# A change to a kernel

A Trainium2 kernel in raw Bass. Each change is traced through the code before it is run; then its result is given, and at the end why.

## The inputs

From the reference program:

~~~python
D_MODEL = 1024
BATCH = 1
SEQ = 1024
DEPTH = 1
GRID_W = 64
CTX_LEN = 256
HEAD_DIM = 64
A_HEADS = 8
A_KV_HEADS = 2
A_WINDOW = 128
A_BLOCK = 128
B_HEADS = 8
NA_MAX_KH = 8
NA_KW = 16
NA_ROW_BLOCK = 2
A_WIDTH = A_HEADS * HEAD_DIM
A_KV_WIDTH = A_KV_HEADS * HEAD_DIM
B_WIDTH = B_HEADS * HEAD_DIM
MIX_WIDTH = A_WIDTH + B_WIDTH
IN_COLS = A_WIDTH + 2 * A_KV_WIDTH + 3 * B_WIDTH
FFN_HIDDEN = -(-8 * D_MODEL // (3 * 256)) * 256
N_MOD = 6
ROPE_BASE = 10000.0
EPS = 1e-6
CHUNK = 64
D_MIX = D_MODEL
D_A = D_MIX // 2
D_B = D_MIX - D_A
A_HEADS_2 = 4
A_HEAD_DIM = D_A // A_HEADS_2
B_HEADS_2 = 4
B_DK = D_B // 2
B_DV = D_B
B_HEAD_K = B_DK // B_HEADS_2
B_HEAD_V = B_DV // B_HEADS_2
B_GATE_RANK = 16
B_GATE_TAU = 16.0
D_FF = 4 * D_MODEL
D_IN = 2 * D_A + 2 * B_DK + 2 * B_DV + B_GATE_RANK
_drawn_inputs = setup_inputs
def setup_inputs(seed=0):
    out = dict(first_inputs(seed))
    for name, value in second_inputs(seed + 1).items():
        if name != "x":
            out[name + "_2"] = value
    return out
def setup_inputs(seed=0):
    import zlib
    import numpy as np
    out = dict(_drawn_inputs(seed))
    spreads = {}
    factors = {'norm1_g': 4.218,
     'qn_a': 8.0,
     'kn_a': 8.0,
     'sink_a': 8.0,
     'qn_b': 8.0,
     'kn_b': 8.0,
     'rpb_b': 8.0,
     'on_a': 3.521,
     'on_b': 3.519,
     'norm2_g': 2.826,
     'gmlp_ln_g_2': 19.262,
     'gmlp_ln_b_2': 45.446,
     'gla_out_g_2': 10.122,
     'gmlp_bs_2': 8.0,
     'gmlp_out_g_2': 6.361,
     'post_mix_g_2': 2.957,
     'pre_ff_g_2': 2.773,
     'post_ff_g_2': 3.1}
    for name, (base, spread) in spreads.items():
        noise = np.random.default_rng([zlib.crc32(name.encode()), seed]).standard_normal(out[name].shape)
        drawn = base * np.exp(spread * noise) if base else spread * noise
        out[name] = __import__('jax').numpy.asarray(drawn.astype(out[name].dtype))
    for name, factor in factors.items():
        out[name] = (out[name] * factor).astype(out[name].dtype)
    return out
~~~

## The kernel

This version passes the check below. Parts that the changes do not touch are left out, as marked.

~~~python
from contextlib import ExitStack
import numpy as np
import concourse.bass as bass
from concourse import mybir
F32 = mybir.dt.float32
F32R = mybir.dt.float32r
ALU = mybir.AluOpType
ACT = mybir.ActivationFunctionType
AX_X = mybir.AxisListType.X
ds = bass.ds
P = 128
D = 1024
S = 1024
CTX = 256
NT = S // P
NC = CTX // P
KT = D // P
HD = 64
A_KV = 128
AW = 512
KVW = A_KV + AW
GRID = 64
PN = 256
# ... lines 24 to 38 left out
def program(nc, t, out):
    BASE, TOP = 16512, 229344
    place = [BASE]
    def at(name, shape, dt, offset):
        return nc.alloc_sbuf_tensor_at(name, [P] + shape, dt, offset=offset)
# ... lines 44 to 65 left out
    junk = at("junk", [D], mybir.dt.bfloat16, region(2 * D))
# ... lines 67 to 76 left out
    stage = at("stage", [2048], F32, ring)
    stage_2 = at("stage_2", [2048], F32, nat + NT * D * 4 + 10 * KVW * 4 + 16384)
    w_hi = at("w_hi", [2, 2048], F32R, ring + 8192)
    w_lo = at("w_lo", [2, 2048], F32R, ring + 8192 * 3)
    ht_hi = at("ht_hi", [KT, S], F32R, ht)
    ht_lo = at("ht_lo", [KT, S], F32R, ht + 32768)
# ... lines 83 to 90 left out
    k_off = nat + NT * D * 4
# ... lines 92 to 131 left out
    with ctx:
        ps = ctx.enter_context(nc.psum_tensor("ps", [P, 8, 512], F32))
        def sem(name):
            return ctx.enter_context(nc.semaphore(name))
# ... lines 136 to 150 left out
        w_landed, w_landed_2, w_hi_done, w_lo_done = sem("w_landed"), sem("w_landed_2"), sem("w_hi_done"), sem("w_lo_done")
        ss_done, ms_done, rs_done = sem("ss_done"), sem("ms_done"), sem("rs_done")
        xn_done, tr_done, th_done, tl_done = sem("xn_done"), sem("tr_done"), sem("th_done"), sem("tl_done")
        dense_done, dense_evac = sem("dense_done"), sem("dense_evac")
# ... lines 155 to 168 left out
        P_X, P_O = 0, 9
        P_Z = P_O + 6
        P_M = P_Z + 10
        T_X, T_C, T_O, T_Z, T_M = 0, 8, 10, 18, 26
        def panel_of(w, col):
            return w[0].rearrange("(k p) n -> p k n", p=P)[:, :, col:col + PN] if isinstance(col, int) else \
                w[0].rearrange("(k p) n -> p k n", p=P)[:, :, ds(col, PN)]
# ... lines 176 to 179 left out
        def in_piece(buffer):
            return buffer[:, :].rearrange("p (k n) -> p k n", k=4)
# ... lines 182 to 185 left out
        def load_weights(sp, p, source, dst=None):
            if isinstance(p, int) and p in SECOND:
                if p > 1:
                    sp.wait_ge(w_lo_done, p)
                sp.dma_start(stage_2[:, :].rearrange("p (k n) -> p k n", k=4 if dst is None else KT), source).then_inc(w_landed_2, 16)
                return
            if not isinstance(p, int) or p > 0:
                sp.wait_ge(w_lo_done, p)
            sp.dma_start(stage_up() if dst is None else dst, source).then_inc(w_landed, 16)
# ... lines 195 to 205 left out
        def mod_bias(sp, h):
            for g in range(4):
                col = 2 * D * (1 + h) + 512 * g
                sp.dma_start(mod_row[32 * g:32 * g + 1, :], t["b_mod"][0:1, col:col + 512]).then_inc(modb_in, 16)
        def mod_store(sp, h):
            sp.wait_ge(modx_row, 4 * (h + 1))
            flat = mod_dram.rearrange("a b -> (a b)")
            for g in range(4):
                col = 2 * D * h + 512 * g
# ... lines 215 to 248 left out
        def norm_tile(pool, j, before, width, groups=1):
# ... lines 250 to 275 left out
        def turn_tile(pe, j, b, before, bank0=4, step=2):
# ... lines 277 to 285 left out
        def turned_hi(act, j, b, before, bank0=4, at=0, step=2):
# ... lines 287 to 289 left out
        def turned_lo(dve, j, b, before, bank0=4, at=0, step=2):
            dve.wait_ge(th_done, before - T_O + j + 1)
            dve.tensor_tensor(tile_cols(ht_lo, j + at), turned(b, bank0, step), tile_cols(ht_hi, j + at).bitcast(F32), ALU.subtract).then_inc(tl_done, 1)
        def norms_pool(pool, n, before, width, groups=1):
# ... lines 294 to 345 left out
        def split_hi(act, p, slot, used=None):
            act.wait_ge(*weights_landed(p))
            if used is None and p >= 2:
                used = panel_used(p - 2)
            if used is not None:
                act.wait_ge(*used)
            act.activation(w_hi[:, slot, :], staged(p)[:, :], ACT.Copy).then_inc(w_hi_done, 1)
# ... lines 353 to 355 left out
        def rows_pe(pe, p, slot, tiles, tiles_before, d0, lag=4, at=0, bank_of=None, weights=None):
            pe.wait_ge(w_lo_done, p + 1)
            views = [w[:, :] for w in weights] if weights else [w[:, slot, :] for w in (w_hi, w_lo)]
            wh, wl = (w.rearrange("p (k n) -> p k n", k=KT) for w in views)
            for j in range(tiles):
                pe.wait_ge(tl_done, tiles_before + j + 1)
                if not isinstance(d0, int) or d0 + j >= lag:
                    pe.wait_ge(dense_evac, d0 + j + 1 - lag)
                bank = (bank_of or bank_of_row)(j)
                for k in range(KT):
                    a, b = (x[:, k, (at + j) * P:(at + j + 1) * P] for x in (ht_hi, ht_lo))
                    pe.matmul(bank, a, wh[:, k, :], start=(k == 0), stop=False)
                    pe.matmul(bank, a, wl[:, k, :], start=False, stop=False)
                    mm = pe.matmul(bank, b, wh[:, k, :], start=False, stop=(k == KT - 1))
                mm.then_inc(dense_done, 1)
                yield j
# ... lines 372 to 375 left out
        X_WIDE = [("q", 0), ("q", AW), ("k", A_KV), ("v", A_KV)]
# ... lines 377 to 380 left out
        D_WIDE = [0, 8, 16, 36]
# ... lines 382 to 392 left out
        def piece_weights(w, part):
            slot = (P_X + (0, 2, 4, 7)[w] + part) % 2
            return (x[:, slot, :].rearrange("p (k n) -> p k n", k=4) for x in (w_hi, w_lo))
        def first_pe(pe):
            for i in range(4):
# ... lines 398 to 402 left out
                for part in range(2):
                    if i == 0:
                        pe.wait_ge(w_lo_done, P_X + part + 1)
                    wh, wl = piece_weights(0, part)
# ... lines 407 to 421 left out
        def wide_pe(pe, w):
            p, d0, half_tile = P_X + (0, 2, 4, 7)[w], D_WIDE[w], 0
            for group in X_GROUPS[w]:
                for part in range(2):
                    if group == X_GROUPS[w][0]:
                        pe.wait_ge(w_lo_done, p + part + 1)
                    wh, wl = piece_weights(w, part)
# ... lines 429 to 445 left out
        def narrow_pe(pe):
            pe.wait_ge(w_lo_done, P_X + 7)
            wh, wl = (x[:, (P_X + 6) % 2, :].rearrange("p (k n) -> p k n", k=KT) for x in (w_hi, w_lo))
# ... lines 449 to 458 left out
        def wide_evict(act, w, j):
            kind, col = X_WIDE[w]
# ... lines 461 to 533 left out
        def head_rows(panel, tiles, t0):
            kind, col, width, _, _ = panel
# ... lines 536 to 610 left out
        def pool_gains(pool, panel, tiles, t0, n):
            kind, col, width, gain, turn = panel
# ... lines 613 to 656 left out
        def keys_pe(pe):
# ... lines 658 to 660 left out
            for j in range(10):
                if j >= 3:
                    pe.wait_ge(kt_lo, j - 2)
                for h in range(5):
                    col = A_KV + P * h if h < 4 else 0
# ... lines 666 to 698 left out
        A, B = 0, 1
# ... lines 700 to 819 left out
        def pe_values(pe, ph, i, n):
# ... lines 821 to 828 left out
            for c, (tile, rows) in enumerate(every):
                for j in range(2):
                    col = HD * j if ph == A else P * i + HD * j
# ... lines 832 to 1097 left out
        def out_scale(dve, j):
            dve.wait_ge(rs_done, T_O + j + 1)
            dve.wait_ge(tr_done, T_O + j - 1)
            dst, root = out_row[j % 2], [rstd[:, 2 * j + g:2 * j + g + 1] for g in range(2)]
# ... lines 1102 to 1252 left out
        LOOK = 5
# ... lines 1254 to 1256 left out
        def seven(tag, n, kinds, w_up, w_down, rows_at, t_at, act_at, s_at, side_at, tiny_at, first=None):
# ... lines 1258 to 1392 left out
            def slot(q):
# ... lines 1394 to 1578 left out
            U = [at(f"{tag}_u{c}", [512], F32, ht + 2048 * od[c]) for c in range(n)]
            V = [at(f"{tag}_v{c}", [512], F32, ht + 2048 * ev[c]) for c in range(n)]
            B = [at(f"{tag}_b{i}", [512], F32, x) for i, x in enumerate(side_at)]
# ... lines 1582 to 1596 left out
            def step_sp(sp, s):
# ... lines 1598 to 1609 left out
                if i == 0:
                    sp.wait_ge(f.made, f0.made + 7 * (Q - 1) + (P5 if c < 8 else P3) + 1)
                    dst, src = U[c], w_rows(c, 0, 0)
                elif i in (1, 4):
                    dst, src = B[s % LOOK], w_rows(c, 0, 1)
                elif i == 2:
                    dst, src = V[c], w_rows(c, 1, 1)
                elif i == 5:
                    dst, src = V[c], w_rows(c, 1, 0)
# ... lines 1619 to 1640 left out
            def t_sum(dve, s):
                i, c = s // n, s % n
                if i in (1, 2, 4, 5):
# ... lines 1644 to 1647 left out
                    x, y, dst = {1: (B[s % LOOK], U[c], U[c]), 2: (V[c], U[c], U[c]), 4: (V[c], B[s % LOOK], V[c]),
                                 5: (V[c], U[c], U[c])}[i]
                    dve.tensor_tensor(dst[:, :], x[:, :], y[:, :], ALU.subtract).then_inc(f.t_sum, 1)
# ... lines 1651 to 1672 left out
            def step_pe(pe, s):
# ... lines 1674 to 1679 left out
                for j in range(4):
# ... lines 1681 to 1685 left out
                    if c == n - 1:
                        mm.then_inc(f.bank_done, 1)
                if c < n - 1:
                    mm.then_inc(f.step_done, 1)
            def tail_pe(pe, j):
# ... lines 1691 to 1694 left out
                mm.then_inc(f.bank_done, 1)
            def y_part(tile, h):
                return y[:, tile, 512 * h:512 * (h + 1)]
            def copies_act(act, i):
# ... lines 1699 to 1702 left out
                for j in range(4):
                    act.wait_ge(f.bank_done, f0.bank_done + 4 * i + j + 1)
                    act.activation(y_part(j, 0) if i == 0 else y_part(4 + j, 1), down_bank(i, j), ACT.Copy).then_inc(f.y_copy, 1)
            def adds_dve(dve, i):
                for j in range(4):
                    y11, y12, y21, y22 = y_part(j, 0), y_part(j, 1), y_part(4 + j, 0), y_part(4 + j, 1)
                    dve.wait_ge(f.bank_done, f0.bank_done + 4 * i + j + 1)
# ... lines 1710 to 1752 left out
        def blocks_pe(pe, f, evac):
            pe.wait_ge(dense_evac, evac - 3)
# ... lines 1755 to 1757 left out
            pe.wait_ge(dense_evac, evac - 2)
# ... lines 1759 to 1763 left out
            pe.wait_ge(dense_evac, evac)
# ... lines 1765 to 1828 left out
        f1 = seven("swiglu", CH1, "gu", ("w_gate", "w_up"), "w_down", k_off, (nat, nat + 16384, k_off + 32768),
                   (k_off + 8192, k_off), k_off + 16384, units(ht, 14, 24, 26, 28, 30), head_gain_at)
        def first_weights_act(act, f, before, behind):
            act.wait_ge(dense_done, before)
# ... lines 1833 to 1856 left out
        def out_load(sp, x):
            sp.dma_start(in_piece(OUT_STAGE[x]), piece_of(t["w_out"], x)).then_inc(OUT_LANDED[x][0], 16)
        def out_split_hi(act, x):
            act.wait_ge(*OUT_LANDED[x])
            if x in OUT_FREE:
                act.wait_ge(dense_done, OUT_FREE[x])
            act.activation(out_w(x)[0], OUT_STAGE[x][:, :], ACT.Copy).then_inc(w_hi_done, 1)
        def out_split_lo(dve, x):
            dve.wait_ge(w_hi_done, P_O + x + 1)
            dve.tensor_tensor(out_w(x)[1], OUT_STAGE[x][:, :], out_w(x)[0].bitcast(F32), ALU.subtract).then_inc(w_lo_done, 1)
        def out_bank(h, i):
            return ps[:, 4 + i if h < 2 else i, :]
        def piece_products(pe, h, bank, rows, weights):
            part = OUT_PIECE[OUT_PART[h][0]][1]
            wh, wl = (w.rearrange("p (k n) -> p k n", k=4) for w in weights)
# ... lines 1872 to 1876 left out
            mm.then_inc(dense_done, 1)
        def out_tile(pe, h, i):
            x, first = OUT_PART[h]
            if i == 0:
                pe.wait_ge(w_lo_done, P_O + x + 1)
            if h == 2:
                pe.wait_ge(tl_done, T_O + NT)
            else:
                pe.wait_ge(tl_done, T_O + first + i + 1)
                if h in (4, 6):
                    pe.wait_ge(dense_evac, D_O + 2 * h + i - 3)
            piece_products(pe, h, out_bank(h, i), slice((first + i) * P, (first + i + 1) * P), out_w(x))
        def merge_sp(sp):
# ... lines 1890 to 1900 left out
            sp.wait_ge(w_lo_done, P_O + 2)
# ... lines 1902 to 1908 left out
            sp.wait_ge(w_lo_done, P_O + 4)
# ... lines 1910 to 1913 left out
            sp.wait_ge(w_lo_done, P_O + 5)
            f1.load(sp, 0)
            sp.wait_ge(w_lo_done, P_O + 6)
# ... lines 1917 to 1919 left out
        def merge_pool(pool):
# ... lines 1921 to 1927 left out
            pool.wait_ge(dense_done, D_O + 4)
# ... lines 1929 to 1948 left out
        def merge_act(act):
# ... lines 1950 to 1952 left out
            def row(j):
                act.wait_ge(dense_done, D_O + 16)
# ... lines 1955 to 1974 left out
            act.wait_ge(dense_done, D_O + 28)
# ... lines 1976 to 1981 left out
            act.wait_ge(dense_done, OUT_END)
            blocks_act(act, f1, (x1_stored, 16 * NT))
        def merge_dve(dve):
            def merge(g, i):
                cols, first = side_of(g)
                n, j = 4 * g + i, first + i
                dve.wait_ge(dense_done, D_O + 8 * g + 4 + i + 1)
# ... lines 1989 to 1992 left out
                dve.tensor_tensor(tmp[:, n % 2, :], out_bank(2 * g, i), mod_2[:, 0, cols], ALU.mult).then_inc(dense_evac, 1)
                dve.wait_ge(dense_evac, D_O + n + 1)
# ... lines 1995 to 2063 left out
        x1_in = [sem(f"x1_in{i}") for i in range(8)]
        g2_in, x2_step, x2_done, x2_last = sem("g2_in"), sem("x2_step"), sem("x2_done"), sem("x2_last")
# ... lines 2066 to 2082 left out
        def swiglu_sp(sp):
            f1.up_sp(sp)
            def beside(sp, s):
                if s == N1 + 1:
                    sp.dma_start(g2[:, :], mod_dram[3].partition_broadcast(P)).then_inc(g2_in, 16)
                    sp.dma_start(gain_z[:, :], t["pre_mix_g_2"][0].partition_broadcast(P)).then_inc(gz_in, 16)
# ... lines 2089 to 2110 left out
        def swiglu_act(act):
            def beside(act, s):
                if s == 3 * N1 + 4:
                    act.wait_ge(*weights_landed(P_Z))
                    act.activation(z0_hi[:, :], z0_raw[:, :], ACT.Copy).then_inc(w_hi_done, 1)
# ... lines 2116 to 2129 left out
        def swiglu_dve(dve):
# ... lines 2131 to 2139 left out
            def last(j):
                part, product = x2_part(8 + j)[2], x1_part[j]
                dve.wait_ge(f1.bank_done, 24 + j + 1)
# ... lines 2143 to 2146 left out
            def scaled(j):
                if j == 0:
                    dve.wait_ge(gz_in, 16)
                x2_ready(dve, j)
                scale_tile(dve, j, j % 2, T_Z, f1.y[:, j, :], gain_z[:, :])
            def beside(dve, s):
# ... lines 2153 to 2164 left out
                if s == 3 * N1 + 6:
                    dve.wait_ge(w_hi_done, P_Z + 1)
                    dve.tensor_tensor(z0_lo[:, :], z0_raw[:, :], z0_hi[:, :].bitcast(F32), ALU.subtract).then_inc(w_lo_done, 1)
# ... lines 2168 to 2171 left out
            turned_lo(dve, 0, 0, T_Z, 0)
            last(0)
            scaled(2)
            for j in range(1, NT):
                turned_lo(dve, j, j % 2, T_Z, 0)
                if j < 4:
                    last(j)
                if j + 2 < NT:
                    scaled(j + 2)
        VW = D // 2
        KW = D // 4
        RANK = 16
        LR = 2 * VW + 2 * KW + 2 * VW
        zu = at("zu", [NT, VW], F32, k_off)
# ... lines 2186 to 2207 stand in the diff
        gate_wb = at("gate_wb", [KW], F32, xnr + 4096)
        mix_c = at("mix_c", [MIXC], F32, xnr + 5120)
        bs_nat = at("bs_nat", [P], F32, xnr + 7232)
        neg_mean, v_sq, v_ms, v_rs, a_sq, a_ms, a_rs = (fixed(x, [NT]) for x in (
            "neg_mean", "v_sq", "v_ms", "v_rs", "a_sq", "a_ms", "a_rs"))
        GH = 4
        CH = 64
        NCH = S // CH
        RING_N = 6
        qe = at("qe", [NT, KW], F32, k_off + 32768)
        la = at("la", [NT, KW], F32, k_off + 16384)
        ke = at("ke", [NT, KW], F32, k_off + 24576)
        kd = at("kd", [NT, KW], F32, k_off + 40960)
        states = at("states", [2, RING_N, P], F32, k_off + 16384)
        scores = [at("scores0", [GH, P], F32, k_off + 49152), at("scores1", [GH, P], F32, k_off + 22528)]
        ws = at("ws", [GH, P], F32, hsq_at)
        ws_t = at("ws_t", [GH, P], F32, ws_t_at)
        qk_t = at("qk_t", [2, GH, P], F32, rope_at)
        grown = [at(f"grown{i}", [2 * KW], F32, rope_at + 2048 * i) for i in range(2)]
        to_end = [at("to_end0", [2 * KW], F32, k_off + 49152), at("to_end1", [2 * KW], F32, hsq_at)]
        cum_mat, rev_mat, bound_hi, bound_lo = (mix_c[:, i * P:(i + 1) * P] for i in range(4))
        chunk_mat = mix_c[:, 4 * P:MIXC]
        o_sq, o_ms, o_rs = (fixed(x, [NT, GH]) for x in ("o_sq", "o_ms", "o_rs"))
        dec = fixed("dec", [2, NCH])
        bs_t = fixed("bs_t", [GH])
        (mix_in, ws_zero, states_zero, gates_done, la_step, la_done, cum_done, rev_done, ecum_done, erev_done, qe_done, ke_done,
         kd_done, dec_done, dec_ready, wst_done, wst_evac, gm_done, gm_evac, asq_done,
         ars_step, a_done, tq_done, tq_evac, sc_step, upd_done, st_done, o_done, o_evac, ors_step, b_step,
         zg_done, b_done) = (sem(x) for x in (
             "mix_in", "ws_zero", "states_zero", "gates_done", "la_step", "la_done", "cum_done", "rev_done", "ecum_done",
             "erev_done", "qe_done", "ke_done", "kd_done", "dec_done", "dec_ready",
             "wst_done", "wst_evac", "gm_done", "gm_evac", "asq_done", "ars_step", "a_done", "tq_done", "tq_evac",
             "sc_step", "upd_done", "st_done", "o_done", "o_evac", "ors_step", "b_step", "zg_done", "b_done"))
        def two(x, g):
# ... lines 2242 to 2247 stand in the diff
            sp.dma_start(w_lr[:, :, :], t["w_in_2"][0].rearrange("(k p) n -> p k n", p=P)[:, :, LR:LR + RANK]).then_inc(lr_in, 16)
            for j in range(NT):
                x2_ready(sp, j)
                sp.dma_start(x2_dram[j * P:(j + 1) * P, :], f1.y[:, j, :]).then_inc(x2_stored, 16)
            sp.wait_ge(tr_done, T_Z + NT)
            for j, name in enumerate(("gmlp_ln_g_2", "gmlp_ln_b_2")):
                sp.dma_start(ln_gain[:, j, :], t[name][0].partition_broadcast(P)).then_inc(ln_in, 16)
            for part in range(2):
                sp.dma_start(gate_wb[RANK * part:RANK * part + RANK, :], t["gla_gate_w_2"][0]).then_inc(early_in, 16)
            sp.dma_start(gate_wb[2 * RANK:2 * RANK + 1, :], t["gla_gate_b_2"][0:1, :]).then_inc(early_in, 16)
            sp.dma_start(mix_c[:, :], t["k_mix"]).then_inc(early_in, 16)
# ... lines 2259 to 2265 stand in the diff
                        sp.dma_start(mix_gain[:, j, :], t[name][0].partition_broadcast(P)).then_inc(mix_in, 16)
            load_weights(sp, P_M, piece_of(t["w_out_2"], 0), in_piece(stage))
            sp.wait_ge(x2_stored, 16 * NT)
        def project_pool(pool):
            pool.wait_ge(x2_last, 8)
            pool.memset(lr_t[0:64, :], 1.0).then_inc(lr_ones, 1)
            pool.wait_ge(dense_evac, E_Z + 2 * NT)
            pool.tensor_tensor(neg_mean[:, :], vsum[:, 0, :], vsum[:, 1, :], ALU.add).then_inc(mean_step, 1)
            pool.wait_ge(mean_step, 1)
            pool.tensor_scalar(neg_mean[:, :], neg_mean[:, :], -1.0 / VW, None, ALU.mult).then_inc(mean_step, 1)
            roots(pool, v_sq[:, :], NT, vsq_done, vrs_step, v_ms[:, :], v_rs[:, :], VW)
            for j in range(NT):
                one = slice(j, j + 1)
                roots(pool, a_sq[:, one], j + 1, asq_done, ars_step, a_ms[:, one], a_rs[:, one], VW, 2 * j)
            pool.wait_ge(mix_in, 48)
            for g in range(8, 24):
                if g % 2 and g > 8 or g == 22:
                    j = 7 if g == 22 else (g - 9) // 2
# ... lines 2284 to 2290 stand in the diff
            n = ms.shape[1]
            pool.tensor_scalar(ms, total, 1.0 / width, EPS, ALU.mult, ALU.add).then_inc(step, 1)
            pool.wait_ge(step, calls + 1)
            pool.tensor_tensor(rs, ms, neg_half[:, 0:n], ALU.pow).then_inc(step, 1)
        def low_rank_pe(pe):
            pe.wait_ge(lr_split, 2)
            pe.wait_ge(dense_evac, E_Z + NT)
            for h in range(2):
                bank = ps[0:2 * RANK, 4 + h, :]
                for k in range(KT):
                    x_hi, x_lo = ht_hi[:, k, h * 512:(h + 1) * 512], ht_lo[:, k, h * 512:(h + 1) * 512]
                    pe.matmul(bank, w_lr_both[:, k, :], x_hi, start=(k == 0), stop=False)
                    mm = pe.matmul(bank, w_lr_both[:, k, :], x_lo, start=False, stop=(k == KT - 1))
                mm.then_inc(lr_done, 1)
        def lower_pair(j):
            return ps[:, j % 2, 0:PN]
        def turn_ws(pe):
            pe.wait_ge(early_in, 80)
            pe.wait_ge(lr_evac, 2)
            pe.wait_ge(ws_zero, 1)
            for h in range(GH):
                pe.transpose(ps[:, 4, h * P:(h + 1) * P], ws[:, h, :], ident[:, :])
            pe.transpose(ps[:, 5, 0:GH], bs_nat[0:GH, :], ident[0:GH, 0:GH]).then_inc(wst_done, 1)
        def gmlp_pe(pe, g):
            pe.wait_ge(wst_evac, 2)
            pe.wait_ge(vn_step, 8 * g + 8)
            for h in range(GH):
                n = GH * g + h
                if n >= 4:
                    pe.wait_ge(gm_evac, n - 3)
                pe.matmul(ps[:, 4 + h, :].rearrange("p (t n) -> p t n", n=P), ws_t[:, h, :],
                          zv[:, 4 * g:4 * g + 4, h * P:(h + 1) * P], start=True, stop=True).then_inc(gm_done, 1)
        def gates_pe(pe):
            pe.wait_ge(gm_evac, 2 * GH)
            for j in range(NT):
                mm = pe.matmul(ps[:, 4 + j // 2, (j % 2) * KW:(j % 2 + 1) * KW], lr_t[0:2 * RANK + 1, j * P:(j + 1) * P],
                               gate_wb[0:2 * RANK + 1, :], start=True, stop=True)
                if j % 2:
                    mm.then_inc(gates_done, 1)
        def sums_pe(pe, g):
            pe.wait_ge(la_done, 4)
            if g >= 2:
                pe.wait_ge(ecum_done, 2 * (g - 2) + 2)
            for c in range(2):
                rows = slice(CH * c, CH * c + CH)
                mm = pe.matmul(ps[rows, 4 + g % 2, :], cum_mat[rows, rows], two(la, g)[rows, :], start=True, stop=True)
            mm.then_inc(cum_done, 1)
            if g >= 2:
                pe.wait_ge(erev_done, g - 1)
            for c in range(2):
                rows = slice(CH * c, CH * c + CH)
                mm = pe.matmul(ps[rows, 6 + g % 2, :], rev_mat[rows, rows], two(la, g)[rows, :], start=True, stop=True)
            mm.then_inc(rev_done, 1)
        def decays_pe(pe):
            pe.wait_ge(ecum_done, 6)
            for j in range(NT):
                for q in range(2):
                    mm = pe.matmul(ps[:, 4, q * NCH + 2 * j:q * NCH + 2 * j + 2], la[:, j, q * P:(q + 1) * P], chunk_mat,
                                   start=True, stop=True)
# ... lines 2350 to 2356 stand in the diff
            pe.wait_ge(ke_done, j // 2 + 1)
            for q in range(4):
                mm = pe.transpose(ps[:, 2, q * P:(q + 1) * P], (qe if q < 2 else ke)[:, j, (q % 2) * P:(q % 2 + 1) * P], ident[:, :])
            mm.then_inc(tq_done, 1)
        def updates(pe, j):
            if j == 0:
# ... lines 2363 to 2369 stand in the diff
                for c in range(2):
                    rows = slice(CH * c, CH * c + CH)
                    dst = ps[CH * (h % 2):CH * (h % 2) + CH, 4 + c, (h // 2) * P:(h // 2 + 1) * P]
                    mm = pe.matmul(dst, kd[rows, j, h * CH:(h + 1) * CH], zvb[rows, j, h * P:(h + 1) * P], start=True, stop=True)
            mm.then_inc(upd_done, 1)
        def by_pair(bank0, col):
            return ps[:, bank0:bank0 + 2, col:col + 2 * P].rearrange("p b (a n) -> p a b n", n=P)
        def scores_of(pe, j):
# ... lines 2378 to 2381 left out
            for h in range(GH):
# ... lines 2383 to 2385 left out
        def mixed_values(pe, j):
# ... lines 2387 to 2393 left out
            for a in range(2):
                for b in range(2):
                    h = 2 * a + b
                    pe.matmul(ps[:, 6 + b, a * P:(a + 1) * P], scores[s][:, h, :], zvb[:, j, h * P:(h + 1) * P], start=True, stop=False)
# ... lines 2398 to 2403 left out
        def between_pe(pe, g):
# ... lines 2405 to 2409 left out
                scores_of(pe, (g - 4) // 2)
                updates(pe, (g - 4) // 2)
            if g % 2 and 7 <= g < 22:
                j = (g - 7) // 2
# ... lines 2414 to 2437 stand in the diff
                act.wait_ge(lr_done, h + 1)
                act.activation(lr_t[0:2 * RANK, h * 512:(h + 1) * 512], ps[0:2 * RANK, 4 + h, :], ACT.Copy).then_inc(lr_evac, 1)
        def gates_act(act, step):
            fn, more = ((ACT.Abs, {}), (ACT.Exp, {"scale": -1.0}), (ACT.Ln, {"bias": 1.0}))[step]
            for g in range(4):
                if step == 0:
                    act.wait_ge(gm_done, 2 * GH)
                    act.wait_ge(gates_done, g + 1)
                else:
                    act.wait_ge(la_step, 4 * step + g - 3)
                src = ps[:, 4 + g, :] if step == 0 else two(la, g)
                act.activation(two(la, g), src, fn, **more).then_inc(la_step, 1)
        def sums_act(act, g):
            act.wait_ge(cum_done, g + 1)
            if g >= 2:
                act.wait_ge(qe_done, g - 1)
            act.activation(grown[g % 2][:, :], ps[:, 4 + g % 2, :], ACT.Exp).then_inc(ecum_done, 1)
            act.activation(two(ke, g), ps[:, 4 + g % 2, :], ACT.Exp, scale=-1.0).then_inc(ecum_done, 1)
            act.wait_ge(rev_done, g + 1)
            if g >= 2:
                act.wait_ge(kd_done, g - 1)
            act.activation(to_end[g % 2][:, :], ps[:, 6 + g % 2, :], ACT.Exp).then_inc(erev_done, 1)
        def turned_qk(act, j):
# ... lines 2461 to 2465 left out
            act.activation(qk_t[:, j % 2, :, :].rearrange("p q n -> p (q n)"), ps[:, 2, :], ACT.Copy).then_inc(tq_evac, 1)
        def gated_square(act, j):
            act.wait_ge(gm_evac, 2 * GH)
            act.wait_ge(asq_done, j) if j else act.wait_ge(vsq_done, NT)
            act.activation(junk[:, 0:VW], zu[:, j, :], ACT.Square, accum_out=a_sq[:, j:j + 1]).then_inc(asq_done, 1)
        def between_act(act, g):
            if g in (2, 4):
                turned_qk(act, g // 2 - 1)
            if g % 2 and 7 <= g < 22:
                j = (g - 7) // 2
                act.wait_ge(o_done, j + 1)
                act.activation(zvb[:, j, :].rearrange("p (a b n) -> p a b n", b=2, n=P), by_pair(6, 0), ACT.Copy)
# ... lines 2478 to 2480 left out
                    act.wait_ge(o_evac, j)
                else:
                    act.wait_ge(asq_done, NT)
                for h in range(GH):
# ... lines 2485 to 2522 stand in the diff
                    if p == 6:
                        gated_square(act, j)
                    if p >= 7:
                        between_act(act, 8 * (p - 7) + j)
        def gmlp_dve(dve):
            for n in range(2 * GH):
# ... lines 2529 to 2535 stand in the diff
            for g in range(4):
# ... lines 2537 to 2548 stand in the diff
                dve.tensor_tensor(two(kd, g), to_end[g % 2][:, :], two(zk, g), ALU.mult).then_inc(kd_done, 1)
        def zeros_dve(dve):
            dve.wait_ge(dec_done, 1)
            dve.memset(states[:, :, 0, :], 0.0).then_inc(states_zero, 1)
        def mask(dve, j):
# ... lines 2554 to 2560 left out
            dve.tensor_tensor(scores[s][:, :, :], scores[s][:, :, :], bcast(bound_lo, 1, GH), ALU.max).then_inc(sc_step, 1)
# ... lines 2562 to 2580 left out
        def finish_a(dve, j):
            dve.wait_ge(ars_step, 2 * j + 2)
            dve.scalar_tensor_tensor(out=zu[:, j, :], in0=zu[:, j, :], scalar=a_rs[:, j:j + 1], in1=mix_gain[:, 0, :],
                                     op0=ALU.mult, op1=ALU.mult).then_inc(a_done, 1)
        def scale_b(dve, j):
            dve.wait_ge(ors_step, 2 * j + 2)
            row = zvb[:, j, :].rearrange("p (h n) -> p h n", n=P)
            dve.tensor_tensor(row, row, bcast(o_rs[:, j, :], 2, P), ALU.mult).then_inc(b_step, 1)
        def finish_b(dve, j):
            dve.wait_ge(zg_done, NT + j + 1)
            dve.wait_ge(b_step, j + 1)
            dve.tensor_tensor(zvb[:, j, :], zvb[:, j, :], zg[:, j, :], ALU.mult).then_inc(b_done, 1)
        def split_z(dve, p):
            split_lo(dve, P_Z + p, (P_Z - P_O + p) % 2)
        def project_dve(dve):
            split_z(dve, 1)
            dve.wait_ge(lr_split, 1)
            dve.tensor_tensor(w_lr_both[:, :, RANK:2 * RANK], w_lr[:, :, :], w_lr_both[:, :, 0:RANK].bitcast(F32), ALU.subtract).then_inc(lr_split, 1)
            split_z(dve, 2)
# ... lines 2600 to 2612 stand in the diff
            for j in range(NT):
                finish_a(dve, j)
            split_z(dve, 8)
            for j in range(NT):
                advance(dve, j)
# ... lines 2618 to 2630 left out
        def normalise_v(dve):
            dve.wait_ge(ln_in, 32)
            dve.wait_ge(vrs_step, 2)
            for j in range(NT):
                dve.scalar_tensor_tensor(out=zv[:, j, :], in0=zv[:, j, :], scalar=neg_mean[:, j:j + 1], in1=ln_gain[:, 0, :],
                                         op0=ALU.add, op1=ALU.mult).then_inc(vn_step, 1)
                dve.wait_ge(vn_step, 2 * j + 1)
                dve.scalar_tensor_tensor(out=zv[:, j, :], in0=zv[:, j, :], scalar=v_rs[:, j:j + 1], in1=ln_gain[:, 1, :],
                                         op0=ALU.mult, op1=ALU.add).then_inc(vn_step, 1)
# ... lines 2640 to 2642 left out
        gm_in, added, gg_in, x3_stored = sem("gm_in"), sem("added"), sem("gg_in"), sem("x3_stored")
        m_sq, m_ms, m_rs, m_scaled = sem("m_sq"), sem("m_ms"), sem("m_rs"), sem("m_scaled")
# ... lines 2645 to 2648 left out
        def leave_sp(sp):
# ... lines 2650 to 2654 left out
            load_weights(sp, P_M + 1, piece_of(t["w_out_2"], 1), in_piece(stage))
# ... lines 2656 to 2658 left out
            load_weights(sp, P_M + 2, piece_of(t["w_out_2"], 2), in_piece(stage))
# ... lines 2660 to 2665 left out
            sp.dma_start(in_piece(stage_x), piece_of(t["w_out_2"], 5)).then_inc(w_landed_2, 16)
# ... lines 2667 to 2669 left out
            sp.wait_ge(w_lo_done, P_M + 5)
            f2.load(sp, 0)
            sp.wait_ge(w_lo_done, P_M + 6)
# ... lines 2673 to 2694 left out
        def leave_pe(pe):
# ... lines 2696 to 2706 left out
            def mixed_tile(h, i):
                x, first = OUT_PART[h]
                if i == 0:
                    pe.wait_ge(w_lo_done, P_M + x + 1)
                pe.wait_ge(tl_done, T_M + first + i + 1)
                if h % 2 == 0:
                    pe.wait_ge(dense_evac, E_M + (2 * h + i - 3 if h else 0))
# ... lines 2714 to 2728 left out
        def leave_act(act):
            def square(g, i):
                n, j = 4 * g + i, OUT_SIDES[g][1] + i
                act.wait_ge(dense_done, D_M + 8 * g + 4 + i + 1)
# ... lines 2733 to 2738 left out
                act.activation(junk[:, 0:512], ps[:, i, :], ACT.Square, accum_out=o_sq[:, j, g % 2:g % 2 + 1]).then_inc(m_sq, 1)
            def split(x):
                if x < 5:
                    split_hi(act, P_M + x, (P_M - P_O + x) % 2, used=(dense_done, MIX_FREE[x]))
                else:
                    act.wait_ge(w_landed_2, 144)
                    act.wait_ge(dense_done, MIX_FREE[x])
                    act.activation(w_hi[:, (P_M - P_O + x) % 2, :], stage_x[:, :], ACT.Copy).then_inc(w_hi_done, 1)
# ... lines 2747 to 2753 left out
            for h in range(7):
                for i in range(4):
# ... lines 2756 to 2764 left out
                    if (h, i) in MIX_ROW:
                        act.wait_ge(dense_done, D_M + 16)
# ... lines 2767 to 2778 left out
            act.wait_ge(dense_done, D_M + 4 * NT)
            act.wait_ge(dense_evac, E_M + 2 * NT)
            blocks_act(act, f2, (x3_stored, 16 * NT))
        def leave_dve(dve):
            def turned_mixed(j):
                dve.wait_ge(th_done, T_M - T_O + j + 1)
                dve.tensor_tensor(ht_lo[:, :, j * P:(j + 1) * P], turned(j % 2),
                                  ht_hi[:, :, j * P:(j + 1) * P].bitcast(F32), ALU.subtract).then_inc(tl_done, 1)
            def evict(g, i):
# ... lines 2788 to 2796 left out
                dve.tensor_tensor(q_nat[:, j, cols], ps[:, i, :], gain_m[:, cols], ALU.mult).then_inc(dense_evac, 1)
            def split(x):
                if x < 5:
                    split_lo(dve, P_M + x, (P_M - P_O + x) % 2)
                else:
                    dve.wait_ge(w_hi_done, P_M + x + 1)
                    dve.tensor_tensor(w_lo[:, (P_M - P_O + x) % 2, :], stage_x[:, :], w_hi[:, (P_M - P_O + x) % 2, :].bitcast(F32),
                                      ALU.subtract).then_inc(w_lo_done, 1)
            def add(k):
                dve.wait_ge(m_rs, k + 1)
                dve.wait_ge(dense_evac, E_M + joined_rows(k))
# ... lines 2808 to 2870 left out
        ge_in, e_scaled, e_done, out_stored = sem("ge_in"), sem("e_scaled"), sem("e_done"), sem("out_stored")
        e_sq, e_ms, e_rs, e_last = sem("e_sq"), sem("e_ms"), sem("e_rs"), sem("e_last")
# ... lines 2873 to 2903 left out
        def ffn_act(act):
            def square(count, source, total):
                if count:
                    act.wait_ge(e_sq, count)
                act.activation(junk[:, 0:source.shape[1]], source, ACT.Square, accum_out=total).then_inc(e_sq, 1)
# ... lines 2909 to 2921 left out
        def ffn_dve(dve):
# ... lines 2923 to 2929 left out
            def last(j):
                part = f2.y[:, 4 + j, 0:512]
                dve.wait_ge(f2.bank_done, f2.before.bank_done + 24 + j + 1)
# ... lines 2933 to 2983 left out
    P=128
# ... lines 2985 to 3023 left out
~~~

## The check

Each version is built for the chip and then run in the instruction-level simulator with its race detector on. The run must end, and the outputs must be finite and agree with the reference within bounds. A version can fail by a data race, a semaphore race, a deadlock, NaN or inf, wrong values, a read of memory that it has not written, or a refusal by the build. The simulator fills memory that was never written with NaN and refuses most reads of bytes that still belong to an earlier tile.

## Change 1, to the kernel above

~~~diff
--- before.py
+++ after.py
@@ -2186,22 +2186,25 @@
         zv = at("zv", [NT, VW], F32, k_off + 16384)
         zq = at("zq", [NT, KW], F32, k_off + 32768)
         zk = at("zk", [NT, KW], F32, k_off + 40960)
+        zqk = at("zqk", [2, NT, KW], F32, k_off + 32768)
         zg = at("zg", [NT, VW], F32, nat)
         zvb = at("zvb", [NT, VW], F32, nat + 16384)
         w_lr = at("w_lr", [KT, RANK], F32, k_off + 49152)
         w_lr_both = at("w_lr_both", [KT, 2 * RANK], F32R, k_off + 49152 + 512)
         lr_t = at("lr_t", [S], F32, rope_at)
         vsum = fixed("vsum", [2, NT])
-        x2_stored, gz_in, lr_in, lr_ones, lr_split, lr_done, lr_evac, z_done = (sem(x) for x in (
-            "x2_stored", "gz_in", "lr_in", "lr_ones", "lr_split", "lr_done", "lr_evac", "z_done"))
+        x2_stored, gz_in, lr_in, lr_ones, lr_split, lr_done, lr_evac, z_half = (sem(x) for x in (
+            "x2_stored", "gz_in", "lr_in", "lr_ones", "lr_split", "lr_done", "lr_evac", "z_half"))
         GELU = ACT.Gelu_apprx_tanh
-        Z_PANELS = [(zv, 0, GELU), (zv, PN, GELU), (zu, 0, GELU), (zu, PN, GELU), (zq, 0, ACT.Copy), (zk, 0, ACT.Copy),
-                    (zvb, 0, ACT.Copy), (zvb, PN, ACT.Copy), (zg, 0, ACT.Silu), (zg, PN, ACT.Silu)]
+        Z_NARROW = {0: (zv, 0, GELU), 1: (zv, PN, GELU), 6: (zvb, 0, ACT.Copy), 7: (zvb, PN, ACT.Copy), 8: (zg, 0, ACT.Silu),
+                    9: (zg, PN, ACT.Silu)}
         Z_FROM = [2, 3, 0, 1] + list(range(4, 10))
         D_Z = D_O + 4 * NT
-        D_M = D_Z + 10 * NT
+        Z_IN = [0, 1, 2, 2, 3, 3, 4, 5, 6, 7]
+        Z_WIDE = {2: 0, 3: 4 * PN}
+        D_M = D_Z + 8 * NT
         E_Z = D_O + 2 * NT
-        E_M = E_Z + 10 * NT
+        E_M = E_Z + 8 * NT
         MIXC = 4 * P + 2
         ln_gain = at("ln_gain", [2, VW], F32, xnr)
         mix_gain = at("mix_gain", [2, VW], F32, xnr)
@@ -2242,6 +2245,9 @@
             return x[:, 2 * g:2 * g + 2, :].rearrange("p t n -> p (t n)")
         early_in, ln_in, mean_step, vsq_done, vrs_step, vn_step = (sem(x) for x in (
             "early_in", "ln_in", "mean_step", "vsq_done", "vrs_step", "vn_step"))
+        def z_piece(p):
+            part, col = p % 2, Z_WIDE[Z_IN[p]]
+            return t["w_in_2"][0].rearrange("(k p) n -> p k n", p=P)[:, 4 * part:4 * part + 4, col:col + AW]
         def project_sp(sp):
             sp.wait_ge(f1.a2_lo, f1.steps)
             load_weights(sp, P_Z + 1, panel_of(t["w_in_2"], Z_FROM[1] * PN))
@@ -2259,7 +2265,10 @@
             sp.dma_start(bs_nat[0:4, :], t["gmlp_bs_2"][0]).then_inc(early_in, 16)
             sp.dma_start(ws[:, :, :], t["gmlp_ws_2"][0].rearrange("h i j -> i h j")).then_inc(mix_in, 16)
             for p in range(2, 10):
-                load_weights(sp, P_Z + p, panel_of(t["w_in_2"], Z_FROM[p] * PN))
+                if Z_IN[p] in Z_WIDE:
+                    load_weights(sp, P_Z + p, z_piece(p), in_piece(stage))
+                else:
+                    load_weights(sp, P_Z + p, panel_of(t["w_in_2"], Z_FROM[p] * PN))
                 if p == 6:
                     sp.wait_ge(vn_step, 2 * NT)
                     for j, name in enumerate(("gmlp_out_g_2", "gla_out_g_2")):
@@ -2284,7 +2293,7 @@
                     if g < 23:
                         roots(pool, o_sq[:, j, :], j + 1, o_evac, ors_step, o_ms[:, j, :], o_rs[:, j, :], P, 2 * j)
                 j, half = g % 8, slice(PN * (g // 8 - 1), PN * (g // 8))
-                pool.wait_ge(dense_evac, E_Z + NT * 7 + g + 1)
+                pool.wait_ge(dense_evac, E_Z + NT * Z_IN[7] + g + 1)
                 pool.tensor_tensor(zg[:, j, half], zg[:, j, half], mix_gain[:, 1, half], ALU.mult).then_inc(zg_done, 1)
         def roots(pool, total, n_done, done_sem, step, ms, rs, width, calls=0):
             pool.wait_ge(done_sem, n_done)
@@ -2350,7 +2359,7 @@
             mm.then_inc(dec_done, 1)
         def turn_qk(pe, j):
             if j == 0:
-                pe.wait_ge(dense_evac, E_Z + 7 * NT)
+                pe.wait_ge(dense_evac, E_Z + NT * Z_IN[7])
             else:
                 pe.wait_ge(tq_evac, j)
             pe.wait_ge(qe_done, j // 2 + 1)
@@ -2363,7 +2372,7 @@
                 pe.wait_ge(dec_ready, 1)
                 pe.wait_ge(ecum_done, 8)
             pe.wait_ge(kd_done, j // 2 + 1)
-            pe.wait_ge(dense_evac, E_Z + 7 * NT + j + 1)
+            pe.wait_ge(dense_evac, E_Z + NT * Z_IN[7] + j + 1)
             if j:
                 pe.wait_ge(st_done, 4 * j)
             for h in range(GH):
@@ -2414,24 +2423,52 @@
                 mixed_values(pe, j)
                 if j + 2 < NT:
                     turn_qk(pe, j + 2)
+        def narrow_z(pe, p):
+            paired = {"lag": 2, "bank_of": lower_pair} if p >= 7 else {}
+            return rows_pe(pe, P_Z + p, (P_Z - P_O + p) % 2, NT, T_Z, E_Z + NT * Z_IN[p], **paired)
+        def wide_z(pe, p):
+            half_tile = 0
+            for group in ((0, 1, 2, 3), (4, 5, 6, 7)):
+                for part in range(2):
+                    if group[0] == 0:
+                        pe.wait_ge(w_lo_done, P_Z + p + part + 1)
+                    slot = (P_Z - P_O + p + part) % 2
+                    wh, wl = (x[:, slot, :].rearrange("p (k n) -> p k n", k=4) for x in (w_hi, w_lo))
+                    for j in group:
+                        if part == 0:
+                            pe.wait_ge(dense_evac, E_Z + NT * Z_IN[p] + j - 3)
+                        for k in range(4):
+                            a, b = (x[:, 4 * part + k, j * P:(j + 1) * P] for x in (ht_hi, ht_lo))
+                            pe.matmul(ps[:, j % 4, :], a, wh[:, k, :], start=(part == 0 and k == 0), stop=False)
+                            pe.matmul(ps[:, j % 4, :], a, wl[:, k, :], start=False, stop=False)
+                            mm = pe.matmul(ps[:, j % 4, :], b, wh[:, k, :], start=False, stop=(part == 1 and k == 3))
+                        if part == 1:
+                            mm.then_inc(dense_done, 1)
+                        elif j == NT - 1:
+                            mm.then_inc(z_half, 1)
+                        yield half_tile
+                        half_tile += 1
         def project_pe(pe):
-            for p in range(1, 10):
-                paired = {"lag": 2, "bank_of": lower_pair} if p >= 7 else {}
-                for j in rows_pe(pe, P_Z + p, (P_Z - P_O + p) % 2, NT, T_Z, E_Z + NT * p, **paired):
-                    if (p, j) == (3, 2):
-                        turn_ws(pe)
-                    if p == 4 and j in (0, 2):
-                        gmlp_pe(pe, j // 2)
-                    if (p, j) == (4, 4):
-                        gates_pe(pe)
-                    if p == 5 and j in (2, 3, 4, 5):
-                        sums_pe(pe, j - 2)
+            for j in narrow_z(pe, 1):
+                pass
+            for h in wide_z(pe, 2):
+                if h == 7:
+                    low_rank_pe(pe)
+                if h == 10:
+                    turn_ws(pe)
+            for h in wide_z(pe, 4):
+                if h in (0, 2):
+                    gmlp_pe(pe, h // 2)
+                if h == 4:
+                    gates_pe(pe)
+                if h in (9, 10, 11, 12):
+                    sums_pe(pe, h - 9)
+            for p in range(6, 10):
+                for j in narrow_z(pe, p):
                     if (p, j) == (6, 0):
                         decays_pe(pe)
                     if p >= 7:
                         between_pe(pe, 8 * (p - 7) + j)
-                if p == 2:
-                    low_rank_pe(pe)
         def low_rank_act(act):
             act.wait_ge(lr_ones, 1)
             for h in range(2):
@@ -2485,38 +2522,60 @@
                     last = act.activation(junk[:, VW + h * P:VW + (h + 1) * P], ps[:, 6 + h % 2, (h // 2) * P:(h // 2 + 1) * P], ACT.Square,
                                           accum_out=o_sq[:, j, h:h + 1])
                 last.then_inc(o_evac, 1)
+        def evict_wide(act, p, j):
+            act.wait_ge(dense_done, D_Z + NT * Z_IN[p] + j + 1)
+            if p == 2:
+                act.activation(zu[:, j, :], ps[:, j % 4, :], GELU).then_inc(dense_evac, 1)
+            else:
+                act.activation(zqk[:, :, j, :], ps[:, j % 4, :].rearrange("p (a n) -> p a n", a=2), ACT.Copy).then_inc(dense_evac, 1)
         def evict_z(act, p, j):
-            dst, col, fn = Z_PANELS[p]
-            act.wait_ge(dense_done, D_Z + NT * p + j + 1)
+            dst, col, fn = Z_NARROW[p]
+            act.wait_ge(dense_done, D_Z + NT * Z_IN[p] + j + 1)
             more = {"accum_out": vsum[:, p, j:j + 1]} if dst is zv else {}
             bank = upper_bank(j) if p == 0 else lower_pair(j) if p >= 7 else bank_of_row(j)
             act.activation(dst[:, j, col:col + PN], bank, fn, **more).then_inc(dense_evac, 1)
         def project_act(act):
-            for p in range(10):
-                if p == 1:
-                    act.wait_ge(lr_in, 16)
-                    act.activation(w_lr_both[:, :, 0:RANK], w_lr[:, :, :], ACT.Copy).then_inc(lr_split, 1)
-                if p == 3:
+            def split(p, used):
+                split_hi(act, P_Z + p, (P_Z - P_O + p) % 2, used=used)
+            split(1, (f1.bank_done, 28))
+            for j in range(4, NT):
+                evict_z(act, 0, j)
+            act.wait_ge(lr_in, 16)
+            act.activation(w_lr_both[:, :, 0:RANK], w_lr[:, :, :], ACT.Copy).then_inc(lr_split, 1)
+            split(2, (f1.bank_done, 28))
+            for j in range(NT):
+                evict_z(act, 1, j)
+            split(3, (dense_done, D_Z + 2 * NT))
+            act.wait_ge(mean_step, 2)
+            for j in range(NT):
+                if j:
+                    act.wait_ge(vsq_done, j)
+                act.activation(junk[:, 0:VW], zv[:, j, :], ACT.Square, bias=neg_mean[:, j:j + 1],
+                               accum_out=v_sq[:, j:j + 1]).then_inc(vsq_done, 1)
+            for j in range(NT):
+                if j == 4:
                     low_rank_act(act)
-                split_hi(act, P_Z + p + 1, (P_Z - P_O + p + 1) % 2, used=(dense_done, D_Z + NT * p) if p else (f1.bank_done, 28))
+                    act.wait_ge(wst_done, 1)
+                    act.activation(ws_t[:, :, :].rearrange("p h n -> p (h n)"), ps[:, 4, :], ACT.Copy).then_inc(wst_evac, 1)
+                    act.activation(bs_t[:, :], ps[:, 5, 0:GH], ACT.Copy).then_inc(wst_evac, 1)
+                    split(4, (z_half, 1))
+                evict_wide(act, 2, j)
+            split(5, (dense_done, D_Z + 3 * NT))
+            for j in range(NT):
+                if j == 4:
+                    for g in range(3):
+                        sums_act(act, g)
+                    split(6, (z_half, 2))
+                    sums_act(act, 3)
+                evict_wide(act, 4, j)
+                if j < 3:
+                    gates_act(act, j)
+            for p in range(6, 10):
+                split(p + 1, (dense_done, D_Z + NT * Z_IN[p]))
                 if p == 6:
                     act.wait_ge(x2_stored, 16 * NT)
-                for j in range(4 if p == 0 else 0, NT):
+                for j in range(NT):
                     evict_z(act, p, j)
-                    if p == 2:
-                        act.wait_ge(mean_step, 2)
-                        if j:
-                            act.wait_ge(vsq_done, j)
-                        act.activation(junk[:, 0:VW], zv[:, j, :], ACT.Square, bias=neg_mean[:, j:j + 1],
-                                       accum_out=v_sq[:, j:j + 1]).then_inc(vsq_done, 1)
-                    if (p, j) == (3, 3):
-                        act.wait_ge(wst_done, 1)
-                        act.activation(ws_t[:, :, :].rearrange("p h n -> p (h n)"), ps[:, 4, :], ACT.Copy).then_inc(wst_evac, 1)
-                        act.activation(bs_t[:, :], ps[:, 5, 0:GH], ACT.Copy).then_inc(wst_evac, 1)
-                    if p == 4 and j >= 5:
-                        gates_act(act, j - 5)
-                    if p == 5 and j in (3, 4, 5, 6):
-                        sums_act(act, j - 3)
                     if (p, j) == (6, 1):
                         act.wait_ge(dec_done, 1)
                         act.activation(dec[:, :, :].rearrange("p q c -> p (q c)"), ps[:, 4, 0:2 * NCH], ACT.Exp).then_inc(dec_ready, 1)
@@ -2529,7 +2588,7 @@
                 h, g = n % GH, n // GH
                 u = zu[:, 4 * g:4 * g + 4, h * P:(h + 1) * P]
                 dve.wait_ge(gm_done, n + 1)
-                dve.wait_ge(dense_evac, E_Z + 4 * NT)
+                dve.wait_ge(dense_evac, E_Z + 3 * NT)
                 dve.scalar_tensor_tensor(out=u, in0=ps[:, 4 + h, :].rearrange("p (t n) -> p t n", n=P), scalar=bs_t[:, h:h + 1],
                                          in1=u, op0=ALU.add, op1=ALU.mult).then_inc(gm_evac, 1)
         def gates_dve(dve):
@@ -2537,12 +2596,12 @@
                 dve.wait_ge(la_step, 8 + g + 1)
                 dve.scalar_tensor_tensor(out=two(la, g), in0=ps[:, 4 + g, :], scalar=0.0, in1=two(la, g),
                                          op0=ALU.min, op1=ALU.subtract).then_inc(la_done, 1)
-        def grown_dve(dve):
-            for g in range(4):
+        def grown_dve(dve, pairs):
+            for g in pairs:
                 dve.wait_ge(ecum_done, 2 * g + 2)
+                dve.wait_ge(dense_evac, E_Z + 3 * NT + 2 * g + 2)
                 dve.scalar_tensor_tensor(out=two(qe, g), in0=two(zq, g), scalar=CH ** -0.5, in1=grown[g % 2][:, :],
                                          op0=ALU.mult, op1=ALU.mult).then_inc(qe_done, 1)
-                dve.wait_ge(dense_evac, E_Z + 5 * NT + 2 * g + 2)
                 dve.tensor_tensor(two(ke, g), two(ke, g), two(zk, g), ALU.mult).then_inc(ke_done, 1)
                 dve.wait_ge(erev_done, g + 1)
                 dve.wait_ge(ke_done, g + 1)
@@ -2600,13 +2659,14 @@
             dve.wait_ge(mix_in, 16)
             dve.memset(ws[0:CH, :, CH:P], 0.0).then_inc(ws_zero, 1)
             split_z(dve, 3)
+            normalise_v(dve)
             split_z(dve, 4)
-            normalise_v(dve)
             split_z(dve, 5)
             gmlp_dve(dve)
             gates_dve(dve)
+            grown_dve(dve, (0, 1))
             split_z(dve, 6)
-            grown_dve(dve)
+            grown_dve(dve, (2, 3))
             split_z(dve, 7)
             zeros_dve(dve)
             dve.wait_ge(mix_in, 48)
~~~

### Trace

1. Hunks in order.
- H1: adds `zqk` [2, NT, KW] at `k_off + 32768`, over `zq` and `zk`. `z_done` becomes `z_half`. Adds `Z_NARROW`, `Z_IN`, `Z_WIDE`. `D_M` and `E_M` use 8·NT.
- H2: `z_piece(p)`, 4 k-tiles by 512 columns.
- H3: `project_sp` loads p = 2..5 by `z_piece`.
- H4 to H6: `dense_evac` waits in Pool, `turn_qk` and `updates` use `Z_IN[7]` = 5.
- H7: `narrow_z`, `wide_z` (banks 0 to 3, whole), new `project_pe` order.
- H8: `evict_wide`, new `project_act` order.
- H9: `gmlp_dve` waits for E_Z + 24.
- H10: `grown_dve(pairs)` waits for E_Z + 24 + 2g + 2 before `qe`.
- H11: `project_dve` order.

2. Do the counts agree? Groups of 8 increments: p0, p1, wide 2, wide 4, p6 to p9, which is 8·NT, equal to `D_M` and `E_M`. Wide 2 evicts to E_Z+17..24, wide 4 to E_Z+25..32, p6 to 33..40, p7 from 41. `turn_qk` waits for E_Z+40, and `updates` and Pool (g = 8 is panel 8, E_Z+49) match the old meaning.

3. Shapes. `z_piece` has part = p % 2, col 0 for p = 2, 3 (old `Z_FROM` 0, 1) and col 1024 for p = 4, 5 (q and k). It is [128, 4, 512], equal to `in_piece(stage)`. If a p in `SECOND` is loaded, `dst` is not None and `stage_2` is viewed with `k=KT`, [128, 8, 256], against a [128, 4, 512] source. `SECOND` is left out, so this stays open. `zqk[:, :, j, :]` puts half 1 at +8192 bytes, which is `zk` at 40960. The matmul output is 512 fp32, one bank, the limit given by the Trainium skill, PSUM — Partial Sum Buffer.

4. PE increments. Half tiles h0-3 are part 0, h4-7 part 1 (dense D_Z+17..20), h8-11 part 0, h12-15 part 1. `z_half` rises at h11: 1 in wide 2, 2 in wide 4. The bank wait is `E_Z + NT * Z_IN[p] + j - 3`: for p = 2, j = 0 it is E_Z+13 (p1 tile 4), and for j = 4 it is E_Z+17, the eviction of tile 0 from bank 0. Reuse of banks 0 to 3 is ordered.

5. Weight slots. `split(3, D_Z+16)` overwrites p1's slot after p1's last matmul. `split(4, (z_half, 1))` overwrites p2's slot, last read at h11. `split(5, D_Z+24)` follows h15. `split(6, (z_half, 2))` follows the same pattern, and `split(7, D_Z+32)` covers p5. Each `w_lo` write waits on its `w_hi_done`.

6. Can wide 2 deadlock? h4 needs `w_lo_done` P_Z+4. ACT reaches `split(3)` after the p1 evictions and DVE follows. `low_rank_pe` after h7 needs E_Z+8 and `lr_split` 2, both met. h8 to h10 need E_Z+17..19. ACT first runs the squares (`mean_step` 2 needs E_Z+16), then evicts j = 0..3. `turn_ws` after h10 needs `lr_evac` 2, given at j == 4 before `wst_done` is awaited. h11 needs E_Z+20, already given. DVE runs `normalise_v` (`vrs_step` 2, from the squares) before `split_z(4)`. No cycle.

7. Can wide 4 deadlock? h0 needs `w_lo_done` P_Z+5 and E_Z+21. `gmlp_pe(0)` needs `vn_step` 8 and `wst_evac` 2. `gmlp_pe(1)` after h2 needs `gm_evac` 1, from DVE behind `split_z(5)` and E_Z+24. ACT gives both without wide 4, since `split(5)` needs only D_Z+24 and the load that waits on `w_lo_done` P_Z+5. `gates_pe` after h4 needs `gm_evac` 8. ACT evicts j = 0 (D_Z+25, at h4), then `gates_act(0)` waits for `gates_done`, which follows h4. Evictions 1 to 3 need h5-7, which carry no further wait in group 0 beyond the weights.

8. The sums. h8, h9 need E_Z+25, 26. `sums_pe(0)` needs `la_done` 4, from `gates_dve` after `la_step` 12, given after evict j = 2. h10, h11 need E_Z+27, 28, given before j == 4. `sums_pe(2)` needs `ecum_done` 2 and `erev_done` 1. `sums_act(2)` needs `qe_done` 1, from `grown_dve` g = 0 at E_Z+26. g = 1 needs E_Z+28. `split(6)` needs `z_half` 2 (h11). `sums_act(3)` needs `cum_done` 4 (after h12), `qe_done` 2 and `kd_done` 2, all given before DVE's `split_z(6)`. g = 2, 3 need E_Z+30, 32, after ACT resumes evicting. No cycle.

9. Does `kd` overwrite `zk` that is still unwritten or being written? `kd` and `qe` alias `zk` and `zq` tile for tile. Pair g is touched after E_Z+24+2g+2, its own eviction. Later evictions write other tiles. The names differ (`zqk` written, `zq` read) at fixed offsets in raw Bass; `qe` over `zq` shows such aliasing, but how the simulator treats a read under another name is not printed, and the Trainium skill does not say.

10. `la` overwrites `zv` and `ke` the upper half. `gates_act(0)` waits for `gm_done` 8, the last PE read of `zv`. `grown[0]` overwrites `lr_t`, read by `gates_pe`; `cum_done` follows it on PE. `to_end[0]` overwrites `w_lr_both`, read long before, and `to_end[1]` overwrites `ws` if `hsq_at` is shared, read before `wst_done`. `grown[g % 2]` reuse waits for `qe_done` g-1. Closed.

11. `two(ke, g)` and `two(kd, g)`: the `ke` product reads `zk` pair g, then `kd` waits `ke_done` g+1. The moved wait precedes both. Closed by that line.

12. Banks 4 to 7. `low_rank_pe` writes 4, 5 after E_Z+8; `turn_ws` waits `lr_evac` 2; `gmlp_pe` waits `wst_evac` 2; `gates_pe` waits `gm_evac` 8; `sums_pe` waits `la_done` 4, after DVE's reads. ACT's reads precede through `la_step`. These start flags clear only their own banks while groups in 0 to 3 are open.

13. The squares. They read `zv` with bias `neg_mean` after `mean_step` 2, which follows E_Z+16, so all `zv` writes are complete. `junk` writes chain on `vsq_done`. `normalise_v` writes `zv` after `vrs_step` 2, after `vsq_done` 8. `gated_square` at p = 6 waits `gm_evac` 8.

14. Narrow p6 starts with d0 = E_Z+32, lag 4: j = 0 waits E_Z+29, the eviction of wide tile 4 from bank 0; j = 3 waits E_Z+32. `bank_of_row` is left out; with bank j % 4 this closes, in both directions (step 4). `decays_pe` on bank 4 waits `ecum_done` 6, the last read of bank 4 (g = 2). `x2_stored` still precedes the `zvb` writes. `zu`, `zq` and `zk` lie at `k_off`, written after the same earlier stage as before.

15. Weighing. No printed line gives a deadlock, count error or unordered access. Open points rest on unseen lines: `SECOND`, `bank_of_row` and the read of `zq` after a write under `zqk`. The riskiest new access is `split(4, (z_half, 1))` overwriting p2's weight slot, closed by `mm.then_inc(z_half, 1)` on the last part-0 matmul, since matmuls complete in program order by the Trainium skill, TensorE: Matmul & The Clock Gate. The forecast is a pass.

Verdict before the run: it passes the check (chance of passing: 70 in 100).

### Result

The version read memory that it had not written, or went out of bounds.

~~~text
RuntimeError: Attempt to read data for sbuf tensor zq_8251 (id: 167) accessed memory that's potentially conflicting with
  - zqk_8253 (line 43, 
~~~

## Trying a fix

The message refuses a read of `zq` (`zq_8251`, id 167) because its bytes may conflict with `zqk_8253`; line 43 is the `return` in `at`, and the rest is cut. `zqk` covers `k_off + 32768` for 16384 bytes, exactly `zq` then `zk`. Change 1 makes `evict_wide` write both through `zqk`, while `grown_dve` still reads `two(zq, g)` and then `two(zk, g)`. Step 9 left this name mismatch open. The semaphore wait orders the accesses but does not give `zq` the bytes. Writer and reader need one name per region. Writing each 256-column half through `zq` and `zk` supplies that for both reads. It also avoids writing one allocation across gaps already holding `qe` or `kd`. The wide matmuls, loads and counts stay.

~~~diff
--- before.py
+++ after.py
@@ -2187,5 +2187,4 @@
         zq = at("zq", [NT, KW], F32, k_off + 32768)
         zk = at("zk", [NT, KW], F32, k_off + 40960)
-        zqk = at("zqk", [2, NT, KW], F32, k_off + 32768)
         zg = at("zg", [NT, VW], F32, nat)
         zvb = at("zvb", [NT, VW], F32, nat + 16384)
@@ -2528,5 +2527,6 @@
                 act.activation(zu[:, j, :], ps[:, j % 4, :], GELU).then_inc(dense_evac, 1)
             else:
-                act.activation(zqk[:, :, j, :], ps[:, j % 4, :].rearrange("p (a n) -> p a n", a=2), ACT.Copy).then_inc(dense_evac, 1)
+                act.activation(zq[:, j, :], ps[:, j % 4, 0:KW], ACT.Copy)
+                act.activation(zk[:, j, :], ps[:, j % 4, KW:2 * KW], ACT.Copy).then_inc(dense_evac, 1)
         def evict_z(act, p, j):
             dst, col, fn = Z_NARROW[p]
~~~

`zq` and `zk` are again written and read under their own names, and the wider `zqk` is gone. The two copies go through the ACT queue in order, and only the second increments `dense_evac`, so its count stays one per tile; `between_act` already relies on one increment after several activations. The new risk is that increment covering the first copy. A later fault in the reordered wide schedule could also have been hidden, but the recounted waits close. Chance of passing: 83 in 100.

The patched version passed the check.

The run confirms that writing through `zq` and `zk` ends the refusal and that the reordered schedule passes; it was not run on a chip. The patch mends only the names and so only quiets the check: the same values go to the same bytes, and no wait is added. It gives up the joint q and k copy: eight evictions become sixteen. The paragraph before the patch is wrong that the gaps held "`qe` or `kd`": between the halves of tile j lie only later q tiles and earlier k tiles, so only `kd` could. Nor did `zqk[:, :, j, :]` write there.

## Why change 1 failed

The check decides it: the simulator refuses most reads of bytes that belong to another tensor, whatever the semaphores say. Before the change `evict_z` wrote these bytes through the `Z_PANELS` entries `(zq, 0, ACT.Copy)` and `(zk, 0, ACT.Copy)`. By the code only the checker objects: the bytes are the same, ordered by `dve.wait_ge(dense_evac, E_Z + 3 * NT + 2 * g + 2)`. A chip was not run.

The trace in hindsight. Step 9 saw the aliasing and let it go: "The names differ (`zqk` written, `zq` read) at fixed offsets in raw Bass; `qe` over `zq` shows such aliasing". It took `qe` as a precedent without checking the direction. `qe` is written under its own name (`out=two(qe, g)`) before `turn_qk` reads it, and `kd` likewise before `updates` does. After the change no printed line writes `zq` or `zk`, since `Z_NARROW` lacks them. The step called the simulator's treatment "not printed", yet the check states that it refuses most reads of bytes still belonging to an earlier tile.

Step 14 repeats the miss: it speaks of `zq` and `zk` as written, though after the change the q and k evictions write those bytes only as `zqk`. Step 15 filed this under "unseen lines", though the deciding lines stand in the diff.

Step 8 says "all given before DVE's `split_z(6)`". That holds for `qe_done` 2 and `kd_done` 2, but `cum_done` 4 comes from PE after h12 and nothing orders it before that split, which does no harm. The patched version keeps the semaphore counts and the `SECOND` and `bank_of_row` uses.

To carry over. When a change adds a tensor at the offset of existing ones and moves the writes to it, list every read under the old names and find a write under that same name before it. An alias that is written under its own name before being read is no precedent for one that is only read.
